# A change to a kernel

A Trainium2 kernel in Tile for eight cores. Each change is traced through the code before it is run; then its result is given, and at the end why.

## The inputs

From the reference program:

~~~python
D_MODEL = 1024
BATCH = 1
SEQ = 256
DEPTH = 2
GRID_W = 64
CTX_LEN = 256
EPS = 1e-6
N_MOD = 9
D_FF = 2816
CONV_A_W = 256
CONV_A_K = 3
SGU_W = 256
SGU_GROUPS = 4
SGU_GROUP_W = SGU_W // SGU_GROUPS
CHUNK = 128
DA_HEADS = 4
DA_HEAD_DIM = 64
DA_W = DA_HEADS * 2 * DA_HEAD_DIM
ROPE_BASE = 10000.0
ROPE_NF = DA_HEAD_DIM // 4
Q_BLOCK = 128
CONF_W = 256
CONF_K = 31
N_BRANCH = 4
A_OFF = 0
B_OFF = A_OFF + 3 * CONV_A_W
Q_OFF = B_OFF + 2 * SGU_W
K_OFF = Q_OFF + DA_W
V_OFF = K_OFF + DA_W
D_OFF = V_OFF + DA_W
G_OFF = D_OFF + 2 * CONF_W
IN_COLS = G_OFF + N_BRANCH * D_MODEL
kernel_name = "hybrid_gated_mixers_dit_block"
_drawn_inputs = setup_float32
def setup_float32(seed: int = 0) -> dict:
    key = jax.random.key(0)
    ks = iter(jax.random.split(key, 32))
    def nrm(shape, scale):
        return scale * jax.random.normal(next(ks), shape, jnp.float32)
    L, D = DEPTH, D_MODEL
    return {
        "x": nrm((BATCH, SEQ, D), 1.0),
        "c": nrm((BATCH, D), 1.0),
        "ctx": nrm((BATCH, CTX_LEN, D), 1.0),
        "c_ctx": nrm((D,), 1.0),
        "w_ada": nrm((L, D, N_MOD * D), 0.5 * D ** -0.5),
        "b_ada": nrm((L, N_MOD * D), 0.02),
        "norm_g": 1.0 + nrm((L, 3, D), 0.02),
        "ffn1_w1": nrm((L, D, D_FF), D ** -0.5),
        "ffn1_w3": nrm((L, D, D_FF), D ** -0.5),
        "ffn1_w2": nrm((L, D_FF, D), D_FF ** -0.5),
        "ffn2_w1": nrm((L, D, D_FF), D ** -0.5),
        "ffn2_w3": nrm((L, D, D_FF), D ** -0.5),
        "ffn2_w2": nrm((L, D_FF, D), D_FF ** -0.5),
        "w_in": nrm((L, D, IN_COLS), D ** -0.5),
        "conv_a_w": nrm((L, CONV_A_K, CONV_A_W), CONV_A_K ** -0.5),
        "w_a_out": nrm((L, CONV_A_W, D), CONV_A_W ** -0.5),
        "sgu_w": nrm((L, SGU_GROUPS, CHUNK, CHUNK), CHUNK ** -0.5),
        "sgu_b": nrm((L, SGU_GROUPS, CHUNK), 0.02),
        "w_b_out": nrm((L, SGU_W, D), SGU_W ** -0.5),
        "lam_p": nrm((L, 4, DA_HEAD_DIM), 0.1),
        "subln_g": 1.0 + nrm((L, 2 * DA_HEAD_DIM), 0.02),
        "w_c_out": nrm((L, DA_W, D), DA_W ** -0.5),
        "conf_dw": nrm((L, CONF_K, CONF_W), CONF_K ** -0.5),
        "conf_db": nrm((L, CONF_W), 0.02),
        "conf_ln_g": 1.0 + nrm((L, CONF_W), 0.02),
        "conf_ln_b": nrm((L, CONF_W), 0.02),
        "w_d_out": nrm((L, CONF_W, D), CONF_W ** -0.5),
        "w_o": nrm((L, D, D), D ** -0.5),
        "final_g": 1.0 + nrm((D,), 0.02),
    }
def setup_float32(seed=0):
    import zlib
    import numpy as np
    out = dict(_drawn_inputs(seed))
    spreads = {}
    factors = {'norm_g': 4.042,
     'sgu_b': 41.232,
     'lam_p': 8.0,
     'subln_g': 64.0,
     'conf_db': 55.934,
     'conf_ln_g': 64.0,
     'conf_ln_b': 64.0,
     'final_g': 7.633}
    for name, (base, spread) in spreads.items():
        noise = np.random.default_rng([zlib.crc32(name.encode()), seed]).standard_normal(out[name].shape)
        drawn = base * np.exp(spread * noise) if base else spread * noise
        out[name] = jnp.asarray(drawn.astype(out[name].dtype))
    for name, factor in factors.items():
        out[name] = (out[name] * factor).astype(out[name].dtype)
    return out
def setup_inputs():
    return {k: jnp.asarray(v).astype(jnp.bfloat16) for k, v in setup_float32(0).items()}
~~~

## The kernel

This version passes the check below. Parts that the changes do not touch are left out, as marked.

~~~python
import math
import ml_dtypes
import numpy as np
import concourse.bass as bass
from concourse import mybir
from concourse.kernels.custom_comms.mesh import tile_mesh_einops_device
F32 = mybir.dt.float32
I32 = mybir.dt.int32
BF = mybir.dt.bfloat16
HF = mybir.dt.float16
ACT = mybir.ActivationFunctionType
OP = mybir.AluOpType
AX = mybir.AxisListType
GROUPS = [list(range(8))]
EPS = 1e-6
RS_A, RS_B, RS_C = -3.1110740893876487, 4.351148311424522, 0.4464342930116356
D_FF_LOC = 352
MT = [(0, 128), (128, 128), (256, 96)]
B_OFF, Q_OFF, D_OFF, G_OFF = 768, 1280, 2816, 3328
RING = ("core_a", "core_b", "hbm")
def input_shard_spec():
    spec = {
# ... lines 23 to 34 left out
def _tables():
# ... lines 36 to 48 left out
    mats = np.concatenate([np.eye(128, dtype=np.float32), rot, np.tile(np.eye(32, dtype=np.float32), (4, 4))], axis=1).astype(ml_dtypes.bfloat16)
    return cs, mats
def kernel(tc, ins, outs):
    nc = tc.nc
    V, S, T = nc.vector, nc.scalar, nc.tensor
# ... lines 54 to 56 left out
    SYNC = mybir.DependencyInfo(mybir.DependencyClass.Sync, mybir.DependencyReason.DATA)
    with ExitStack() as es:
        cp = es.enter_context(tc.sbuf_pool(name="const", bufs=1))
# ... lines 60 to 62 left out
        def bank(dt=F32, n=512, tag="mm", bufs=5):
            return pp.tile([128, n], dt, name=tag, tag=tag, bufs=bufs)
        def small(dt=F32, n=512):
            return bank(dt, n, tag="sm", bufs=3)
        W = {}
        loadq = []
        def want(us, key, out, in_):
            loadq.append((us, key, out, in_))
        def issue(after=None):
            us, _, out, in_ = loadq.pop(0)
            ld = nc.sync.dma_start(out=out, in_=in_)
            if after is not None:
                tc.add_manual_dep(ld.ins, after.ins.name, SYNC, reason="load after an exchange")
            return us
        def need(key, after=None):
            while any(e[1] == key for e in loadq):
                issue(after)
        def release(us, after=None):
            while loadq and us >= 0.5 * loadq[0][0]:
                us -= issue(after)
        cs_np, mats_np = _tables()
        cs_d = nc.inline_tensor(cs_np, name="rope_cs")
        mats_d = nc.inline_tensor(mats_np, name="id_rot")
        cin = cp.tile([128, 2], BF, name="cin")
        xin = ap.tile([64, 1024], BF, name="xin", tag="w4", bufs=1)
        mats = cp.tile([128, 384], BF, name="mats")
        ident, rotm = mats[:, 0:128], mats[:, 128:256]
        stage = ap.tile([48, 128], BF, name="stage", tag="o")
        stageb = ap.tile([72, 2, 128], BF, name="stageb", tag="osq")
        stage3 = ap.tile([124, 128], BF, name="stage3", tag="o1")
        nc.scalar.dma_start(out=cin[:, 0:1], in_=ins["c"][:, :].rearrange("o p -> p o"))
        nc.scalar.dma_start(out=cin[:, 1:2], in_=ins["c_ctx"][:].unsqueeze(1))
        nc.scalar.dma_start(out=xin[32:64, :], in_=ins["ctx"][0, :, :])
        ones_r = cp.tile([1, 64], BF, name="ones_r")
        V.memset(ones_r[:], 1.0)
        early = cp.tile([1, 1], F32, name="early")
# ... lines 99 to 103 left out
        def want_ada(l, i):
            rest = list(loadq)
            del loadq[:]
            for j in range(3 * i, 3 * i + 3):
                t = wp.tile([128, 1024], BF, name="wada", tag="wada", bufs=3)
                want(0.8, ("ada", l, j), t[:], ins["w_ada"][l, :, 1024 * j : 1024 * j + 1024])
                ada_w[l, j] = t
            loadq.extend(rest)
        def want_ffn(l, n):
            w1 = wp.tile([128, 8, D_FF_LOC], BF, name="w1", tag="w1", bufs=2)
            w3 = wp.tile([128, 8, D_FF_LOC], BF, name="w3", tag="w3", bufs=2)
            w2 = wp.tile([128, 3, 1024], BF, name="w2", tag="w2", bufs=2)
            for i, w, m in ((0, w1, "_w1"), (1, w3, "_w3")):
                r = ins[n + m][l].rearrange("(k p) c -> p k c", p=128)
                for a in range(2):
                    want(1.1, (n, l, i), w[:, 4 * a : 4 * a + 4, :], r[:, 4 * a : 4 * a + 4, :])
            want(1.6, ("w2", n, l), w2[:, 0:2, :], ins[n + "_w2"][l, 0:256, :].rearrange("(m p) c -> p m c", p=128))
            want(0.6, ("w2", n, l), w2[0:96, 2, :], ins[n + "_w2"][l, 256:352, :])
            W[n, l] = (w1, w3, w2)
        def want_mix(l):
            win = ins["w_in"][l].rearrange("(k p) c -> p k c", p=128)
            wc = wp.tile([128, 8, 3, 128], BF, name="wc", tag="wc", bufs=2)
            for i in range(3):
                want(1.5, ("wc", l), wc[:, :, i, :], win[:, :, bass.ds(hi * 128 + (Q_OFF + 512 * i), 128)])
            wg = wp.tile([128, 8, 4, 128], BF, name="wg", tag="wg", bufs=1)
# ... lines 129 to 131 left out
            wd = wp.tile([128, 8, 512], BF, name="wd", tag="wd", bufs=1)
            for a in range(2):
                want(1.6, ("wd", l), wd[:, 4 * a : 4 * a + 4, :], win[:, 4 * a : 4 * a + 4, D_OFF : D_OFF + 512])
            wb = wp.tile([128, 8, 384], BF, name="wb", tag="wb", bufs=1)
            want(1.6, ("wb", l), wb[:, :, 0:256], win[:, :, B_OFF + 256 : B_OFF + 512])
            want(1.5, ("wb", l), wb[:, :, 256:384], win[:, :, bass.ds(j01 * 128 + B_OFF, 128)])
            wa = wp.tile([128, 8, 3, 128], BF, name="wa", tag="wa", bufs=1)
# ... lines 139 to 142 left out
            wbo = wp.tile([128, 10, 128], BF, name="wbo", tag="wbo", bufs=2)
# ... lines 144 to 147 left out
            wo = wp.tile([128, 1024], BF, name="wo", tag="wo", bufs=2)
            want(0.8, ("wo", l), wo[:], ins["w_o"][l])
            W["mix", l] = (wc, wd, wb, wa, wg, wbo, wo)
        stage2 = cp.tile([28, 128], BF, name="stage2")
        lamb = cp.tile([128, 2, 4, 64], BF, name="lamb")
        wsn = cp.tile([128, 2, 2, 128], BF, name="wsn")
        sgb = cp.tile([1, 2, 2, 128], BF, name="sgb")
        csT = cp.tile([128, 2, 256], F32, name="csT")
# ... lines 156 to 159 left out
        def want_vectors():
            for l in range(2):
                want(0.1, "vec", stage2[14 + 3 * l : 17 + 3 * l, :], ins["conv_a_w"][l, :, bass.ds(j01 * 128, 128)])
            want(0.3, "vec", lamb[:], ins["lam_p"][:, :, :].partition_broadcast(128))
            want(0.1, "vec", sgb[:], ins["sgu_b"][:, bass.ds(j01 * 2, 2), :].unsqueeze(0))
            want(0.7, "vec", csT[:], cs_d[:].rearrange("p (a t) -> p a t", a=2))
            for l in range(2):
                want(0.3, "vec", wsn[:, l], ins["sgu_w"][l, bass.ds(j01 * 2, 2)].rearrange("g p q -> p g q"))
        want_ffn(0, "ffn1")
        want_ada(0, 0)
        release(2.3)
        nc.sync.dma_start(out=mats[:], in_=mats_d[:])
        nc.sync.dma_start(out=xin[0:32, :], in_=ins["x"][0, :, :])
        release(1)
        ones_d = cp.tile([128, 128], BF, name="ones_d")
        V.memset(ones_d[:], 1.0 / 1024)
        ones_c = cp.tile([128, 128], BF, name="ones_c")
        V.memset(ones_c[:], 1.0 / 256)
        epsr = cp.tile([1, 192], F32, name="epsr")
        V.memset(epsr[:, 0:128], EPS)
        V.memset(epsr[:, 128:192], 1.0)
        identh = cp.tile([128, 128], HF, name="identh")
        sumk = cp.tile([128, 128], F32, name="sumk")
        sc0 = cp.tile([128, 2], F32, name="sc0")
        S.activation(out=sc0[:], in_=cin[:], func=ACT.Tanh, scale=0.5)
        V.scalar_tensor_tensor(out=sc0[:], in0=sc0[:], scalar=1.0, in1=cin[:], op0=OP.add, op1=OP.mult)
        sc = cp.tile([128, 2], HF, name="sc")
        V.tensor_scalar(out=sc[:], in0=sc0[:], scalar1=0.5, scalar2=None, op0=OP.mult)
        xr = []
        es.enter_context(tc.manual_schedule(engines={mybir.EngineType.PE}))
        for s in range(2):
            xr.append(cp.tile([128, 8, 32], F32, name=f"xr{s}"))
        def load_residual():
            tp = small(BF, 1024)
            for k in range(8):
                T.transpose(out=tp[:, 64 * k : 64 * k + 64], in_=xin[:, 128 * k : 128 * k + 128], identity=ident[0:64, 0:64])
            tpv = tp[:, 0:512].rearrange("p (k s t) -> p s k t", k=8, s=2)
            for s in (1, 0):
                V.tensor_copy(out=xr[s][:], in_=tpv[:, s])
        vecT = cp.tile([128, 48], F32, name="vecT")
        vecB = cp.tile([128, 2, 72], F32, name="vecB")
        dwT = cp.tile([128, 124], F32, name="dwT")
        def load_vectors():
            tp = small(BF, 1024)
            for l in range(2):
                T.transpose(out=tp[:, 72 * l : 72 * l + 72], in_=stageb[:, l, :], identity=ident[0:72, 0:72])
            V.tensor_scalar(out=vecB[:].rearrange("p l i -> p (l i)"), in0=tp[:, 0:144], scalar1=1.0, scalar2=None, op0=OP.mult)
            tp = small(BF, 1024)
            T.transpose(out=tp[:, 0:48], in_=stage[:], identity=ident[0:48, 0:48])
            V.tensor_copy(out=vecT[:], in_=tp[:, 0:48])
        def load_taps():
            tp = small(BF, 1024)
            T.transpose(out=tp[:, 128:252], in_=stage3[:], identity=ident[0:124, 0:124])
            V.tensor_scalar(out=dwT[:], in0=tp[:, 128:252], scalar1=0.5, scalar2=None, op0=OP.mult)
        def g_of(i):
            return vecT[:, 8 * i : 8 * i + 8]
        def rsqrt_steps(v, shape, tag):
            y, z, t, u = (ap.tile(shape, F32, name="rs_" + n, tag=tag + n) for n in "yztu")
            return [
                lambda: V.tensor_scalar(out=y[:].bitcast(I32), in0=v.bitcast(I32), scalar1=-0.5, scalar2=float(0x5F300000), op0=OP.mult, op1=OP.add),
                lambda: V.tensor_tensor(out=t[:], in0=v, in1=y[:], op=OP.mult),
                lambda: V.tensor_scalar(out=z[:], in0=y[:], scalar1=RS_C, scalar2=None, op0=OP.mult),
                lambda: V.tensor_tensor(out=u[:], in0=t[:], in1=y[:], op=OP.mult),
                lambda: V.scalar_tensor_tensor(out=t[:], in0=u[:], scalar=RS_A, in1=u[:], op0=OP.add, op1=OP.mult),
                lambda: V.scalar_tensor_tensor(out=z[:], in0=t[:], scalar=RS_B, in1=z[:], op0=OP.add, op1=OP.mult),
            ], z
        def rsqrt(v, shape, tag, hook=None, out=None):
            y = ap.tile(shape, F32, name="rs_y", tag=tag + "y")
            z = ap.tile(shape, F32, name="rs_z", tag=tag + "z")
            t = ap.tile(shape, F32, name="rs_t", tag=tag + "t")
            u = ap.tile(shape, F32, name="rs_u", tag=tag + "u")
# ... lines 231 to 233 left out
            V.tensor_tensor(out=u[:], in0=t[:], in1=y[:], op=OP.mult)
            if hook:
                hook()
            V.scalar_tensor_tensor(out=t[:], in0=u[:], scalar=RS_A, in1=u[:], op0=OP.add, op1=OP.mult)
            V.scalar_tensor_tensor(out=z[:] if out is None else out, in0=t[:], scalar=RS_B, in1=z[:], op0=OP.add, op1=OP.mult)
            return z
        def add_eps(ps, n):
            T.matmul(out=ps[:, 0:n], lhsT=epsr[0:1, 0:128], rhs=epsr[0:1, 128 : 128 + n], start=True, stop=False)
        def allgather(dst, src, stream):
            tile_mesh_einops_device(tc, dst, src, repeat="R p f -> S p R f", replica_groups=GROUPS, stream=stream)
        def alltoall(dst, src, stream):
            tile_mesh_einops_device(tc, dst, src, rearrange="R p S f -> S p R f", replica_groups=GROUPS, stream=stream)
        mods, nrm, gate = {}, {}, {}
        MV = [cp.tile([128, 72, 2], F32, name=f"mods{l}") for l in range(2)]
# ... lines 248 to 250 left out
        def ada(l, g):
            n, js = 3, range(3 * g, 3 * g + 3)
            ps = small()
            for a, j in enumerate(js):
                need(("ada", l, j))
                for k in range(8):
                    c = 16 * a + 2 * k
                    x_ = T.matmul(out=ps[:, c : c + 2], lhsT=ada_w[l, j][:, 128 * k : 128 * k + 128], rhs=sc[:], start=True, stop=True)
            m = ap.tile([128, 8 * n, 2], F32, name="mloc", tag="mloc")
            V.tensor_copy(out=m[:].rearrange("p a s -> p (a s)"), in_=ps[:, 0 : 16 * n])
            mg = ap.tile([128, 8, 16 * n], F32, name="mg", tag="mg")
# ... lines 262 to 265 left out
        def ada_fin():
            l, g, mg = pend_mod[0]
            c = slice(24 * g, 24 * g + 24)
            V.tensor_reduce(out=MV[l][:, c, :].rearrange("p a s -> p (a s)"), in_=mg[:].rearrange("p r f -> p f r"), axis=AX.X, op=OP.add)
            V.tensor_tensor(out=MV[l][:, c, :], in0=MV[l][:, c, :], in1=vecB[:, l, c].unsqueeze(2).broadcast_to([128, 24, 2]), op=OP.add)
            mod_scales(l, g)
            mod_gates(l, g)
        def mod_scales(l, i):
            a = cp.tile([128, 8, 2], F32, name=f"na{l}{i}")
            V.scalar_tensor_tensor(
                out=a[:], in0=mods[l, 3 * i + 1], scalar=1.0, in1=g_of(3 * l + i).unsqueeze(2).broadcast_to([128, 8, 2]),
                op0=OP.add, op1=OP.mult,
            )
            nrm[l, i] = a
        def mod_gates(l, i):
            g = cp.tile([128, 8, 2], F32, name=f"gt{l}{i}")
            V.tensor_scalar(out=g[:], in0=mods[l, 3 * i + 2], scalar1=(0.5 if i == 1 else 0.25), scalar2=None, op0=OP.mult)
            gate[l, i] = g
        def bt(a, s):
            return a[:, :, s : s + 1].broadcast_to([128, 8, 32])
        def bk(r):
            return r.unsqueeze(1).broadcast_to([128, 8, 32])
        SN = ("x", "c")
        st_ps, st_sq, st_xa = {}, {}, {}
        def square(s):
            sq = ap.tile([128, 8, 32], BF, name="sq", tag=f"sq{s}")
            S.activation(out=sq[:], in_=xr[s][:], func=ACT.Square)
            st_sq[s] = sq
        def mean_sq(s):
            ps = small()
            add_eps(ps, 32)
            for k in range(8):
                T.matmul(out=ps[:, 0:32], lhsT=ones_d[:], rhs=st_sq[s][:, k, :], start=False, stop=(k == 7))
            return rsqrt(ps[:, 0:32], [128, 32], f"rn{s}")
        def scaled(s, a):
            xa = ap.tile([128, 8, 32], F32, name="xa", tag=f"xa{s}")
            V.tensor_tensor(out=xa[:], in0=xr[s][:], in1=a, op=OP.mult)
            st_xa[s] = xa
        HB = {}
        def gather(l, i, s, h):
            if i == 1:
                dst = HB["m", l][:, BASE[s] : BASE[s] + 8, :]
            else:
                hb = ap.tile([128, 8, 256], HF, name="hb", tag=f"hp{s}")
                HB[l, i, s] = hb
                dst = hb[:]
            allgather(dst, h[:].rearrange("p k t -> p (k t)"), SN[s])
        def norm_out(l, i, s):
            return h_out(l, i, s, mean_sq(s)[:])
        def h_out(l, i, s, r):
            by_r(s, r)
            return h_send(l, i, s)
        def by_r(s, r):
            V.tensor_tensor(out=st_xa[s][:], in0=st_xa[s][:], in1=bk(r), op=OP.mult)
        def norm_a(s):
            norm_a.r[s] = mean_sq(s)
        norm_a.r = {}
        def norm_b(s):
            by_r(s, norm_a.r[s][:])
        def h_send(l, i, s):
            xa = st_xa[s]
            h = ap.tile([128, 8, 32], HF, name="h", tag=f"h{s}")
            x_ = V.tensor_tensor(out=h[:], in0=xa[:], in1=bt(mods[l, 3 * i], s), op=OP.add)
            gather(l, i, s, h)
            return x_
        RB = {}
        def project_rs(l, i, s, klist, act=False, hook=None, alt=False):
            part = ap.tile([128, 8, 8, 32], HF, name="part", tag=f"hp{s}")
            first = None
            nk = len(klist)
            banks = {}
            def mms(ft, lo, hi_):
                nonlocal first
                if lo == 0:
                    banks[ft] = bank()
                for n in range(lo, hi_):
                    lhs, rhs = klist[n]
                    mm = T.matmul(out=banks[ft][:, 0:256], lhsT=lhs(ft), rhs=rhs, start=(n == 0), stop=(n == nk - 1))
                    first = first or mm
            lead = 3 if alt else 2 if nk > 1 else 0
            for ft in range(lead):
                mms(ft, 0, nk - 1)
            for ft in range(8):
                if hook and ft == 4:
                    hook()
                mms(ft, nk - 1 if ft < lead else 0, nk)
                src = banks[ft][:, 0:256].rearrange("p (c t) -> p c t", c=8)
                g = gate[l, i][:, ft, s : s + 1]
                if ft < act or (ft < 7 if nk > 1 and not alt else ft % 2 == 0):
                    S.activation(out=part[:, :, ft, :], in_=src, func=ACT.Copy, scale=g)
                else:
                    V.tensor_scalar(out=part[:, :, ft, :], in0=src, scalar1=g, scalar2=None, op0=OP.mult)
            rb = ap.tile([128, 8, 256], HF, name="rb", tag=f"rb{s}", bufs=1)
            alltoall(rb[:], part[:].rearrange("p c f t -> p c (f t)"), SN[s])
            RB[s] = rb
            return first
        def reduce_upd(l, i, s, nxt, lazy=False):
            rb = RB[s]
            ps = small()
            first = None
            for r in range(8):
# ... lines 367 to 369 left out
            if lazy:
                h = ap.tile([128, 8, 32], BF, name="h", tag=f"h{s}")
                V.tensor_tensor(out=h[:], in0=xr[s][:], in1=bt(nrm[nxt], s), op=OP.mult)
                square(s)
                hb = ap.tile([128, 8, 256], BF, name="hb", tag=f"hp{s}")
# ... lines 375 to 380 left out
        LZ = {}
        def lazy_r(l, i, s):
            ps = small()
            add_eps(ps, 32)
            for k in range(8):
                T.matmul(out=ps[:, 0:32], lhsT=ones_d[:], rhs=st_sq[s][:, k, :], start=False, stop=(k == 7))
            rr = ap.tile([128, 2, 32], F32, name="rr", tag="rr", bufs=1)
            rsqrt(ps[:, 0:32], [128, 32], f"rn{s}", out=rr[:, 0, :])
            V.tensor_tensor(out=rr[:, 1, :], in0=ps[:, 0:32], in1=rr[:, 0, :], op=OP.mult)
            rg = ap.tile([128, 8, 64], F32, name="rg", tag="br2", bufs=1)
            allgather(rg[:], rr[:].rearrange("p a t -> p (a t)"), "m2")
            ri = ap.tile([128, 8, 32], BF, name="ri", tag="q_my", bufs=1)
            S.copy(out=ri[:], in_=rg[:, :, 32:64])
            LZ[l, i, s] = rg, ri
        def lazy_shift(l, i, s):
            sh = ap.tile([128, 8], HF, name="sh", tag="sh")
            V.tensor_copy(out=sh[:], in_=mods[l, 3 * i][:, :, s])
            LZ["s", l, i, s] = sh
        def lazy_row(l, i, s):
            b = ap.tile([128, 2, D_FF_LOC], BF, name="lzb", tag="qk", bufs=1)
            nc.gpsimd.memset(b[:], 0.0)
            LZ["b", l, i, s] = b
        def lazy_bias(l, i, s, a, hook=None):
            w = W["ffn2", l][a]
            need(("ffn2", l, a))
            b, sh = LZ["b", l, i, s], LZ["s", l, i, s]
            ps = small()
            for k in range(8):
                if hook and k == 4:
                    hook()
                T.matmul(out=ps[0:1, 0:D_FF_LOC], lhsT=sh[:, k : k + 1], rhs=w[:, k, :], start=(k == 0), stop=(k == 7))
            S.copy(out=b[0:1, a, :], in_=ps[0:1, 0:D_FF_LOC])
        def warm(n):
            ps = small()
            for _ in range(n):
                T.matmul(out=ps[:], lhsT=ident, rhs=wsT[:].rearrange("p a b -> p (a b)"), start=True, stop=True)
        HID = {}
        ndiag = [0]
        def up(l, i, s, m, hook=None, inner=None, end=None, ik=5):
# ... lines 420 to 422 left out
            if m == 0:
                HID[s] = ap.tile([128, 3, 256], HF, name="hid", tag=f"hid{s}")
# ... lines 425 to 428 left out
            t = ap.tile([128, 256], F32, name="ff_t", tag="ff_t", bufs=2)
            late1 = lazy and m == 0
            pss = {}
            def main(a, w):
                nonlocal first, mm
                ps = pss[a] = bank()
                for k in range(8):
                    if inner and a == 0 and k == ik:
                        inner()
                    mm = T.matmul(
                        out=ps[0:n, 0:256], lhsT=w[:, k, o : o + n],
                        rhs=hb[:, :, 32 * k : 32 * k + 32], start=(k == 0), stop=(k == 7 and not lazy),
                    )
                    first = first or mm
            def rank1(a):
                return T.matmul(out=pss[a][0:n, 0:256], lhsT=LZ["b", l, i, s][:, a, o : o + n], rhs=LZ[l, i, s][1][:].rearrange("p r t -> p (r t)"), start=False, stop=True)
            mm = None
            if late1:
                main(0, w1)
                main(1, w3)
            for a, w in enumerate((w1, w3)):
# ... lines 450 to 454 left out
                if lazy:
                    rg = LZ[l, i, s][0][0:n, :, 0:32]
                    tv = t[0:n, :].rearrange("p (r t) -> p r t", r=8)
                    if a == 0:
                        th = ap.tile([128, 2, 256], F32, name="ff_u", tag="rp1", bufs=1)
                        V.tensor_tensor(out=tv, in0=ps[0:n, 0:256].rearrange("p (r t) -> p r t", r=8), in1=rg, op=OP.mult)
                        S.activation(out=th[0:n, 0, :], in_=t[0:n, :], func=ACT.Tanh, scale=0.5)
                        V.tensor_tensor(out=th[0:n, 1, :].rearrange("p (r t) -> p r t", r=8), in0=tv, in1=rg, op=OP.mult)
                        if hook:
                            hook()
                        V.scalar_tensor_tensor(out=t[0:n, :], in0=th[0:n, 0, :], scalar=1.0, in1=th[0:n, 1, :], op0=OP.add, op1=OP.mult)
                    else:
                        V.tensor_tensor(out=hid[0:n, m, :], in0=t[0:n, :], in1=ps[0:n, 0:256], op=OP.mult)
                elif a == 0:
# ... lines 469 to 472 left out
                    V.scalar_tensor_tensor(out=t[0:n, :], in0=t[0:n, :], scalar=1.0, in1=ps[0:n, 0:256], op0=OP.add, op1=OP.mult)
                    if hook:
                        hook()
                else:
                    V.tensor_tensor(out=hid[0:n, m, :], in0=t[0:n, :], in1=ps[0:n, 0:256], op=OP.mult)
# ... lines 478 to 480 left out
            return first
        def down(l, i, s, hook=None, alt=False):
            need(("w2", "ffn1" if i == 0 else "ffn2", l))
            w2 = W["ffn1" if i == 0 else "ffn2", l][2]
            hid = HID[s]
            return project_rs(l, i, s, [
                ((lambda ft, m=m, n=n: w2[0:n, m, 128 * ft : 128 * ft + 128]), hid[0:n, m, :])
                for m, (o, n) in enumerate(MT)
            ], hook=hook, alt=alt)
        lam_init = [0.8 - 0.6 * math.exp(-0.3 * l) for l in range(2)]
        lam = cp.tile([128, 2], F32, name="lam")
        subg = cp.tile([128, 2], F32, name="subg")
        lnh = cp.tile([128, 8], F32, name="lnh")
        wsT = cp.tile([128, 4, 128], BF, name="wsT")
        vecU = cp.tile([128, 28], F32, name="vecU")
        def late_setup_b():
            need("vec")
            tp = small(BF, 1024)
            T.transpose(out=tp[:, 0:28], in_=stage2[:], identity=ident[0:28, 0:28])
            V.tensor_copy(out=vecU[:], in_=tp[:, 0:28])
            V.tensor_scalar(out=lnh[:], in0=vecU[:, 4:12], scalar1=0.5, scalar2=None, op0=OP.mult)
            lprod = ap.tile([128, 4, 64], F32, name="lprod", tag="rp2", bufs=1)
            lv = lamb[:].rearrange("p l (a b) d -> p (l a) b d", b=2)
            V.tensor_tensor(out=lprod[:], in0=lv[:, :, 0, :], in1=lv[:, :, 1, :], op=OP.mult)
            lsum = cp.tile([128, 4], F32, name="lsum")
            V.tensor_reduce(out=lsum[:], in_=lprod[:], axis=AX.X, op=OP.add)
            S.activation(out=lsum[:], in_=lsum[:], func=ACT.Exp)
            late_setup_b.lsum = lsum
            tp = small(BF, 1024)
            for i in range(4):
                T.transpose(out=tp[:, 128 * i : 128 * i + 128], in_=wsn[:, i // 2, i % 2, :], identity=ident)
            V.tensor_copy(out=wsT[:].rearrange("p a b -> p (a b)"), in_=tp[:, 0:512])
        def late_setup_c():
            lsum = late_setup_b.lsum
            for l in range(2):
                V.scalar_tensor_tensor(
                    out=lam[:, l : l + 1], in0=lsum[:, 2 * l : 2 * l + 1], scalar=lam_init[l],
                    in1=lsum[:, 2 * l + 1 : 2 * l + 2], op0=OP.add, op1=OP.subtract,
                )
                V.tensor_scalar(out=subg[:, l : l + 1], in0=vecU[:, 12 + l : 13 + l], scalar1=1.0 - lam_init[l], scalar2=None, op0=OP.mult)
        o_eps = cp.tile([128, 129], F32, name="o_eps")
        V.memset(o_eps[:, 128:129], math.sqrt(128 * EPS))
        DG = {}
        dgA = cp.tile([128, 2, 3, 128], BF, name="dgA")
        def diag_a():
            for l in range(2):
                for k in range(3):
                    c = 14 + 3 * l + k
                    nc.gpsimd.tensor_scalar(out=dgA[:, l, k, :], in0=ident, scalar1=vecU[:, c : c + 1], scalar2=None, op0=OP.mult)
        def diag_part(l, n):
            if l not in DG:
                DG[l] = [wp.tile([128, 2, 31, 128], BF, name="diag", tag="diag", bufs=1), 0]
            dg, lo = DG[l]
            DG[l][1] = hi_ = min(62, lo + n)
            for i in range(lo, hi_):
                t, k = i // 31, i % 31
                c = l * 62 + k * 2 + t
                S.activation(out=dg[:, t, k, :], in_=ident, func=ACT.Copy, scale=dwT[:, c : c + 1])
        def diag_dve(l, n):
            dg, lo = DG[l]
            DG[l][1] = hi_ = min(62, lo + n)
            for i in range(lo, hi_):
                t, k = i // 31, i % 31
                c = l * 62 + k * 2 + t
                V.tensor_scalar(out=dg[:, t, k, :], in0=ident, scalar1=dwT[:, c : c + 1], scalar2=None, op0=OP.mult)
        BASE = (1, 10)
        def mixer(l):
# ... lines 548 to 554 left out
            def hs(s, k):
                return hM[:, BASE[s] : BASE[s] + 8, 32 * k : 32 * k + 32]
            qk = ap.tile([128, 2, 2, 256], HF, name="qk", tag="qk", bufs=1)
            vall = ap.tile([128, 4, 128], HF, name="vall", tag="vall", bufs=1)
            q_my = ap.tile([128, 2, 128], HF, name="q_my", tag="q_my", bufs=1)
            send1 = ap.tile([128, 384], HF, name="send1", tag="send1", bufs=1)
            send2 = ap.tile([128, 128], HF, name="send2", tag="send2", bufs=1)
            sendd = ap.tile([128, 128], HF, name="sendd", tag="sendd", bufs=1)
            tgt = ap.tile([128, 2, 4, 256], HF, name="tg", tag="tg", bufs=1)
            ST = {}
            def qk_(s):
# ... lines 566 to 568 left out
                raw = None if s else ap.tile([128, 2, 256], HF, name="qkraw", tag="qkraw", bufs=1)
                t1 = None if s else ap.tile([128, 2, 256], F32, name="rp1", tag="rp1", bufs=1)
# ... lines 571 to 584 left out
            def vv(s):
                pv = bank()
                for k in range(8):
                    mm = T.matmul(out=pv[:, 0:256], lhsT=wc[:, k, 2, :], rhs=hs(s, k), start=(k == 0), stop=(k == 7))
                    ST["vv", s] = ST.get(("vv", s)) or mm
                vT = ap.tile([128, 256], HF, name="vT", tag="vT")
                x_ = S.copy(out=vT[:], in_=pv[:, 0:256])
                ST["vT", s] = vT
                return x_
            def rope():
                pr = bank()
                T.matmul(out=pr[:], lhsT=rotm, rhs=ST["raw"][:].rearrange("p a t -> p (a t)"), start=True, stop=True)
                t2 = ap.tile([128, 2, 256], F32, name="rp2", tag="rp2", bufs=1)
                V.tensor_tensor(out=t2[:], in0=pr[:].rearrange("p (a t) -> p a t", a=2), in1=csT[:, 1:2, :].broadcast_to([128, 2, 256]), op=OP.mult)
                V.tensor_tensor(out=qk[:, :, 0, :], in0=ST["t1"][:], in1=t2[:], op=OP.add)
                V.tensor_scalar(out=q_my[:, 0, :], in0=qk[:, 0, 0, bass.ds(j01 * 128, 128)], scalar1=-0.125, scalar2=None, op0=OP.mult)
            def vtr(s):
                vT = ST["vT", s]
                pt = small(HF, 1024)
                for c in range(2):
                    x_ = T.transpose(out=pt[:, 128 * c : 128 * c + 128], in_=vT[:, 128 * c : 128 * c + 128], identity=identh[:])
                S.copy(out=vall[:, 2 * s : 2 * s + 2, :].rearrange("p a b -> p (a b)"), in_=pt[:, 0:256])
                return x_
            def scores(s):
                keys = 256 if s else 512
                mx = ap.tile([128, 2], F32, name="mx", tag=f"mx{s}")
                ls = ap.tile([128, 2], F32, name="ls", tag=f"ls{s}")
# ... lines 612 to 618 left out
                for m in range(2):
                    V.tensor_reduce(out=mx[:, m : m + 1], in_=pss[m][:, 0:keys], axis=AX.X, op=OP.min)
                    p = ap.tile([128, 512], BF, name="prob", tag=f"prob{m}")
# ... lines 622 to 627 left out
            def attn_t(s):
                nk = 2 if s else 4
                aT = []
                for m in range(2):
# ... lines 632 to 635 left out
                    t = ap.tile([128, 512], BF, name="aT", tag=f"aT{m}")
# ... lines 637 to 639 left out
                rl = ap.tile([128, 2], F32, name="rl", tag=f"rl{s}")
# ... lines 641 to 643 left out
            def pv(s):
# ... lines 645 to 654 left out
                o1 = ap.tile([128, 128], F32, name="o1", tag="o1")
# ... lines 656 to 658 left out
                junk = ap.tile([128, 129], F32, name="osq", tag="osq")
                ss = ap.tile([128, 1], F32, name="oss", tag=f"oss{s}")
                S.activation(out=junk[:], in_=o[:], func=ACT.Square, scale=128.0**-0.5, accum_out=ss[:])
                r = rsqrt(ss[:], [128, 1], f"ro{s}")
                on = ap.tile([128, 128], HF, name="on", tag="on")
# ... lines 664 to 666 left out
            def otr(s):
                pt = small(HF, 1024)
                x_ = T.transpose(out=pt[:, 0:128], in_=ST["on", s][:], identity=identh[:])
                V.tensor_scalar(out=send1[:, 256:384] if s else send2[:], in0=pt[:, 0:128], scalar1=subg[:, l : l + 1], scalar2=None, op0=OP.mult)
                return x_
            def windows():
                src = hM[:, 0:10, :] if last else hM[:]
                w4 = ap.tile([128, 8, 4, 32], HF, name="w4", tag="w4", bufs=1)
                V.tensor_copy(out=w4[:], in_=src[:, bass.ds(wpid * 2 + off, 4), :].rearrange("p s (k t) -> p k s t", k=8))
                w6 = ap.tile([128, 8, 6, 32], HF, name="w6", tag="w6", bufs=1)
                V.tensor_copy(out=w6[:], in_=src[:, bass.ds(whi * 4 + off, 6), :].rearrange("p s (k t) -> p k s t", k=8))
                ST["w4"] = w4[:].rearrange("p k s t -> p k (s t)")
                ST["w6"] = w6[:].rearrange("p k s t -> p k (s t)")
            def d_up():
# ... lines 681 to 687 left out
                tg = ap.tile([128, 2, 94], F32, name="d_t", tag="d_t", bufs=1)
                S.activation(out=tg[:], in_=psv[:, 2:4, :], func=ACT.Tanh, scale=0.5)
                hd = ap.tile([128, 2, 94], HF, name="d_h", tag="d_h", bufs=1)
                V.scalar_tensor_tensor(out=hd[:], in0=tg[:], scalar=1.0, in1=psv[:, 0:2, :], op0=OP.add, op1=OP.mult)
                ST["hd"] = hd
            def d_conv(t):
                hd = ST["hd"]
                if t == 0:
                    ST["hc"] = ap.tile([128, 2, 64], HF, name="d_c", tag="d_c", bufs=1)
                ps = bank()
                for k in range(31):
                    T.matmul(out=ps[:, 0:64], lhsT=diag[:, t, k, :], rhs=hd[:, t, k : k + 64], start=(k == 0), stop=(k == 30))
                V.tensor_scalar(out=ST["hc"][:, t, :], in0=ps[:, 0:64], scalar1=vecU[:, 2 * l + t : 2 * l + t + 1], scalar2=None, op0=OP.add)
            def d_mean():
                hc = ST["hc"]
                pm = small()
                for t in range(2):
                    T.matmul(out=pm[:, 0:64], lhsT=ones_c[:], rhs=hc[:, t, :], start=(t == 0), stop=(t == 1))
                cen = ap.tile([128, 2, 64], F32, name="d_n", tag="d_n", bufs=1)
                V.tensor_tensor(out=cen[:], in0=hc[:], in1=pm[:, 0:64].unsqueeze(1).broadcast_to([128, 2, 64]), op=OP.subtract)
                csq = ap.tile([128, 2, 64], BF, name="d_q", tag="d_q", bufs=1)
                S.activation(out=csq[:], in_=cen[:], func=ACT.Square)
                ST["cen"], ST["csq"] = cen, csq
            def d_var():
                cen, csq = ST["cen"], ST["csq"]
                pm = small()
                add_eps(pm, 64)
                for t in range(2):
                    T.matmul(out=pm[:, 0:64], lhsT=ones_c[:], rhs=csq[:, t, :], start=False, stop=(t == 1))
                ST["pm"] = pm
            def d_out():
                cen, pm = ST["cen"], ST["pm"]
                r = rsqrt(pm[:, 0:64], [128, 64], "rd")
                y = ap.tile([128, 2, 64], F32, name="d_y", tag="d_y")
                th = ap.tile([128, 2, 64], F32, name="d_th", tag="d_th")
# ... lines 723 to 730 left out
            def b_up():
# ... lines 732 to 738 left out
                a = ap.tile([128, 384], F32, name="ge_a", tag="ge_a", bufs=1)
# ... lines 740 to 742 left out
                uv = ap.tile([128, 384], F32, name="ge_o", tag="ge_o", bufs=1)
                V.scalar_tensor_tensor(out=uv[:], in0=a[:], scalar=1.0, in1=ps[:, 0:384], op0=OP.add, op1=OP.mult)
                ST["uv"] = uv
            def b_norm():
                uv = ST["uv"]
                st = ap.tile([128, 6], F32, name="b_st", tag="b_st", bufs=1)
                V.bn_stats(out=st[:], in_=uv[:, 0:256])
                mv = ap.tile([128, 2], F32, name="b_mv", tag="b_mv", bufs=1)
                V.bn_aggr(out=mv[:], in_=st[:])
                V.tensor_scalar(out=mv[:, 1:2], in0=mv[:, 1:2], scalar1=4 * EPS, scalar2=None, op0=OP.add)
                r = rsqrt(mv[:, 1:2], [128, 1], "rb")
                vn = ap.tile([128, 128], HF, name="b_vn", tag="b_vn", bufs=1)
                V.tensor_scalar(out=vn[:], in0=uv[:, bass.ds(j01 * 128, 128)], scalar1=mv[:, 0:1], scalar2=r[:], op0=OP.subtract, op1=OP.mult)
                ST["vn"] = vn
            def b_gate():
                uv, vn = ST["uv"], ST["vn"]
                ps = small()
                for g in range(2):
                    o = ps[64 * g : 64 * g + 64, 0:128]
                    T.matmul(out=o, lhsT=ones_r[:], rhs=sgb[:, l, g, :], start=True, stop=False)
                    T.matmul(out=o, lhsT=vn[:, 64 * g : 64 * g + 64], rhs=wsT[:, 2 * l + g, :], start=False, stop=True)
                V.scalar_tensor_tensor(out=send1[:, 128:256], in0=ps[:, 0:128], scalar=0.5, in1=uv[:, 256:384], op0=OP.mult, op1=OP.mult)
            def a_all():
# ... lines 766 to 771 left out
                cg = ap.tile([128, 130], F32, name="a_c", tag="a_c", bufs=1)
                S.copy(out=cg[:], in_=ps[:, 0:130])
                u = ap.tile([128, 130], HF, name="a_u", tag="a_u", bufs=1)
                V.tensor_tensor(out=u[:], in0=cg[:], in1=ps[:, 130:260], op=OP.mult)
                bg = ap.tile([128, 128], F32, name="a_b", tag="a_b", bufs=1)
                S.copy(out=bg[:], in_=ps[:, 260:388])
                ST["u"], ST["bg"] = u, bg
            def a_conv():
                ps = small()
                for k in range(3):
                    T.matmul(out=ps[:, 0:128], lhsT=dgA[:, l, k, :], rhs=ST["u"][:, k : k + 128], start=(k == 0), stop=(k == 2))
                V.tensor_tensor(out=send1[:, 0:128], in0=ST["bg"][:], in1=ps[:, 0:128], op=OP.mult)
            def gates(s, i2):
                need(("wg", l, i2))
                ps = bank()
                first = None
                for u2 in range(2):
                    i = 2 * i2 + u2
                    for k in range(8):
                        mm = T.matmul(out=ps[:, 256 * u2 : 256 * u2 + 256], lhsT=wg[:, k, i, :], rhs=hs(s, k), start=(k == 0), stop=(k == 7))
                        first = first or mm
                S.activation(out=tgt[:, s, 2 * i2 : 2 * i2 + 2, :].rearrange("p a t -> p (a t)"), in_=ps[:], func=ACT.Tanh, scale=0.5)
                return first
            def branch_ag1():
                n = 256 if last else 384
                br = ap.tile([128, 8, n], HF, name="br1", tag="br1", bufs=1)
                allgather(br[:], send1[:, 0:n], "m")
                ST["br1"] = br
            def branch_agd():
                br = ap.tile([128, 8, 128], HF, name="brd", tag="brd", bufs=1)
                allgather(br[:], sendd[:], "c")
                ST["brd"] = br
            def branch_ag2():
                br = ap.tile([128, 8, 128], HF, name="br2", tag="br2", bufs=1)
                allgather(br[:], send2[:], "m2")
                ST["br2"] = br
            def sums(ps, c, kl):
                first = None
                for n, (lhs, rhs) in enumerate(kl):
                    x_ = T.matmul(out=ps[:, c : c + 256], lhsT=lhs, rhs=rhs, start=(n == 0), stop=(n == len(kl) - 1))
                    first = first or x_
                return first
            def merge_ab(s):
# ... lines 815 to 822 left out
                m = ap.tile([128, 512], HF, name="mrg", tag="mrg")
# ... lines 824 to 826 left out
                mg = ap.tile([128, 256], HF, name="mgd", tag=f"mgd{s}", bufs=1)
# ... lines 828 to 830 left out
            def merge_one(s, i, kl):
                ps = small()
                x_ = sums(ps, 0, kl)
                m = ap.tile([128, 256], HF, name="mr1", tag="mr1")
                V.scalar_tensor_tensor(out=m[:], in0=tgt[:, s, i, :], scalar=1.0, in1=ps[:, 0:256], op0=OP.add, op1=OP.mult)
                mg = ST["mg", s]
                V.tensor_tensor(out=mg[:], in0=mg[:], in1=m[:], op=OP.add)
                return x_
            def merge_d(s):
                return merge_one(s, 3, [(wbo[:, 8 + t, :], ST["brd"][:, 4 * s : 4 * s + 4, 64 * t : 64 * t + 64]) for t in range(2)])
            def merge_c(s):
                return merge_one(s, 2, [
                    (wbo[:, 4 + h, :], ST["br1"][:, 2 * h : 2 * h + 2, 256:384] if s else ST["br2"][:, 2 * h : 2 * h + 2, :])
                    for h in range(4)
                ])
            def proj(s, act=False, hook=None):
                need(("wo", l))
                mg = ST["mg", s]
                return project_rs(l, 1, s, [((lambda ft: wo[:, 128 * ft : 128 * ft + 128]), mg[:])], act, hook)
            fn = dict(qk=qk_, vv=vv, rope=rope, vtr=vtr, ST=ST, scores=scores, attn_t=attn_t, pv=pv, otr=otr, windows=windows, d_up=d_up,
                      d_conv=d_conv, d_mean=d_mean, d_var=d_var, d_out=d_out, b_up=b_up, b_norm=b_norm, b_gate=b_gate, a_all=a_all, gates=gates,
# ... lines 852 to 854 left out
        hM_ = ap.tile([128, 19, 256], HF, name="hM", tag="hM", bufs=1)
# ... lines 856 to 858 left out
        X, C = 0, 1
        with tc.manual_schedule(engines={mybir.EngineType.DVE}):
# ... lines 861 to 865 left out
            sq2 = ap.tile([128, 2, 8, 32], BF, name="sq2", tag="w6", bufs=1)
# ... lines 867 to 869 left out
            for k in range(8):
                T.matmul(out=ps[:, 0:64].rearrange("p (s t) -> p s t", s=2), lhsT=ones_d[:], rhs=sq2[:, :, k, :], start=False, stop=(k == 7))
            st, r2 = rsqrt_steps(ps[:, 0:64], [128, 64], "r2")
            ada_fin()
            for s in (C, X):
                st_xa[s] = ap.tile([128, 8, 32], F32, name="xa", tag=f"xa{s}")
            def by_scale(s):
                V.tensor_tensor(out=st_xa[s][:], in0=xr[s][:], in1=bt(nrm[0, 0], s), op=OP.mult)
# ... lines 878 to 882 left out
            st[4]()
            load_taps()
            st[5]()
            for s in (C, X):
                h_out(0, 0, s, r2[:, 32 * s : 32 * s + 32])
            V.tensor_copy(out=identh[:], in_=ident)
            V.tensor_copy(out=sumk[:], in_=mats[:, 256:384])
        diag_part(0, 8)
        wu = small()
        for _ in range(9):
            T.matmul(out=wu[:], lhsT=ident, rhs=W["ffn1", 0][0][:, 0:4, 0:128], start=True, stop=True)
        want_vectors()
        want_mix(0)
# ... lines 896 to 958 left out
        with tc.manual_schedule(engines={mybir.EngineType.DVE}):
# ... lines 960 to 972 left out
            lazy_bias(0, 2, X, 0)
            reduce_upd(0, 1, X, (0, 2), True)
            m["proj"](C, 5, lambda: lazy_r(0, 2, X))
            lazy_bias(0, 2, X, 1)
        want_ffn(1, "ffn1")
        want_mix(1)
        want_ada(1, 0)
        def ffn_pair(l, i, order, pre, nxt, mid, rel, late=False):
            a, b = order
            u = up(l, i, a, 0)
# ... lines 983 to 1005 left out
        def mid0(p):
            if p == 0:
                ada(1, 0)
                want_ada(1, 1)
            if p == 1:
                ada_fin()
            if p == 2:
                ada(1, 1)
        ndiag[0] = 2
        with tc.manual_schedule(engines={mybir.EngineType.DVE}):
            ffn_pair(0, 2, (X, C), (lambda: reduce_upd(0, 1, C, (0, 2)), lambda: norm_a(C), lambda: h_send(0, 2, C)), (1, 0), mid0, (6, 0, 0, 5.6, 0, 1), True)
        want_ada(1, 2)
        want_ffn(1, "ffn2")
        def mid1(p):
            if p == 1:
                ada_fin()
            if p == 2:
                ada(1, 2)
# ... lines 1024 to 1068 left out
        lazy_bias(1, 2, X, 1)
        reduce_upd(1, 1, X, (1, 2), True)
        warm(2)
        lazy_r(1, 2, X)
# ... lines 1073 to 1075 left out
        for k in range(1, 3):
            up(1, 2, X, k)
        down(1, 2, X, alt=True)
        warm(7)
        rb = RB[X]
        ps = small()
        for r in range(8):
            T.matmul(out=ps[:, 0:256], lhsT=ident, rhs=rb[:, r, :], start=(r == 0), stop=(r == 7))
        V.tensor_tensor(out=xr[X][:], in0=xr[X][:], in1=ps[:, 0:256].rearrange("p (k t) -> p k t", k=8), op=OP.add)
        square(X)
        xo = ap.tile([128, 2, 4, 32], BF, name="xo", tag="xo", bufs=1)
        V.tensor_tensor(
            out=xo[:].rearrange("p a k t -> p k a t"), in0=xr[X][:].rearrange("p (k a) t -> p k a t", a=2),
            in1=vecU[:, 20:28].rearrange("p (k a) -> p k a", a=2).unsqueeze(3).broadcast_to([128, 4, 2, 32]), op=OP.mult,
        )
        ps = small()
        for j in range(2):
            T.matmul(out=ps[:, 0:1], lhsT=st_sq[X][:, 4 * j : 4 * j + 4, :].rearrange("p k t -> p (k t)"), rhs=ones_d[:, 0:1], start=(j == 0), stop=(j == 1))
        qs = ap.tile([128, 1], F32, name="qs", tag="qs")
        V.tensor_copy(out=qs[:], in_=ps[:, 0:1])
        ps = small()
        T.matmul(out=ps[:, 0:1], lhsT=epsr[0:1, 0:128], rhs=epsr[0:1, 128:129], start=True, stop=False)
        T.matmul(out=ps[:, 0:1], lhsT=sumk[:], rhs=qs[:], start=False, stop=True)
        pt = small(BF, 1024)
        for a in range(2):
            T.transpose(out=pt[:, 128 * a : 128 * a + 128], in_=xo[:, a].rearrange("p k t -> p (k t)"), identity=ident)
        r = rsqrt(ps[:, 0:1], [128, 1], "rf")
        fo = ap.tile([128, 256], BF, name="fo", tag="fo")
        V.tensor_scalar(out=fo[:], in0=pt[:, 0:256], scalar1=r[:], scalar2=None, op0=OP.mult)
        fin = ap.tile([128, 8, 256], BF, name="fin", tag="br1")
# ... lines 1106 to 1111 left out
~~~

## The check

Each version is built for the chip and then run in the instruction-level simulator with its race detector on. The run must end, and the outputs must be finite and agree with the reference within bounds. A version can fail by a data race, a semaphore race, a deadlock, NaN or inf, wrong values, a read of memory that it has not written, or a refusal by the build. The simulator fills memory that was never written with NaN and refuses most reads of bytes that still belong to an earlier tile. Tile gives a tile its slot at its first write; tiles of one tag take their slots in the order in which the code first writes them, while other ready work may be reordered; a deadlock over slots is found when the kernel is built.

## Change 1, to the kernel above

~~~diff
--- before.py
+++ after.py
@@ -179,7 +179,6 @@
         V.memset(epsr[:, 0:128], EPS)
         V.memset(epsr[:, 128:192], 1.0)
         identh = cp.tile([128, 128], HF, name="identh")
-        sumk = cp.tile([128, 128], F32, name="sumk")
         sc0 = cp.tile([128, 2], F32, name="sc0")
         S.activation(out=sc0[:], in_=cin[:], func=ACT.Tanh, scale=0.5)
         V.scalar_tensor_tensor(out=sc0[:], in0=sc0[:], scalar=1.0, in1=cin[:], op0=OP.add, op1=OP.mult)
@@ -342,11 +341,11 @@
                     lhs, rhs = klist[n]
                     mm = T.matmul(out=banks[ft][:, 0:256], lhsT=lhs(ft), rhs=rhs, start=(n == 0), stop=(n == nk - 1))
                     first = first or mm
-            lead = 3 if alt else 2 if nk > 1 else 0
+            lead = 3 if nk > 1 else 0
             for ft in range(lead):
                 mms(ft, 0, nk - 1)
             for ft in range(8):
-                if hook and ft == 4:
+                if hook and ft == 6:
                     hook()
                 mms(ft, nk - 1 if ft < lead else 0, nk)
                 src = banks[ft][:, 0:256].rearrange("p (c t) -> p c t", c=8)
@@ -886,7 +885,6 @@
             for s in (C, X):
                 h_out(0, 0, s, r2[:, 32 * s : 32 * s + 32])
             V.tensor_copy(out=identh[:], in_=ident)
-            V.tensor_copy(out=sumk[:], in_=mats[:, 256:384])
         diag_part(0, 8)
         wu = small()
         for _ in range(9):
@@ -1089,13 +1087,12 @@
             in1=vecU[:, 20:28].rearrange("p (k a) -> p k a", a=2).unsqueeze(3).broadcast_to([128, 4, 2, 32]), op=OP.mult,
         )
         ps = small()
-        for j in range(2):
-            T.matmul(out=ps[:, 0:1], lhsT=st_sq[X][:, 4 * j : 4 * j + 4, :].rearrange("p k t -> p (k t)"), rhs=ones_d[:, 0:1], start=(j == 0), stop=(j == 1))
-        qs = ap.tile([128, 1], F32, name="qs", tag="qs")
-        V.tensor_copy(out=qs[:], in_=ps[:, 0:1])
-        ps = small()
         T.matmul(out=ps[:, 0:1], lhsT=epsr[0:1, 0:128], rhs=epsr[0:1, 128:129], start=True, stop=False)
-        T.matmul(out=ps[:, 0:1], lhsT=sumk[:], rhs=qs[:], start=False, stop=True)
+        for k in range(8):
+            T.matmul(
+                out=ps[:, 0:1], lhsT=st_sq[X][:, k, :].unsqueeze(1).broadcast_to([128, 4, 32]), rhs=ones_d[:, 0:1],
+                start=False, stop=(k == 7),
+            )
         pt = small(BF, 1024)
         for a in range(2):
             T.transpose(out=pt[:, 128 * a : 128 * a + 128], in_=xo[:, a].rearrange("p k t -> p (k t)"), identity=ident)
~~~

### Trace

**Step 1. The hunks in order.**
- Hunk 1 removes `sumk = cp.tile([128, 128], F32, name="sumk")`, 512 bytes per partition of the `const` pool.
- Hunk 2a changes `lead` in `project_rs` from 3 for `alt`, 2 for other `nk > 1`, else 0, to 3 for every `nk > 1`, else 0. It touches PSUM tag `mm` (bufs=5).
- Hunk 2b moves `hook()` from before `ft == 4` to before `ft == 6`. It touches whatever the hooks touch.
- Hunk 3 removes `V.tensor_copy(out=sumk[:], in_=mats[:, 256:384])` from a DVE program-order block.
- Hunk 4, in the tail, removes the two `st_sq` matmuls, the `qs` copy, one `small()` tile and the `sumk` matmul. It adds eight matmuls whose `lhsT` is a broadcast view `[128, 4, 32]`.

**Step 2. Who still reads the removed names?** In the printed lines `sumk` is written once after `h_out(0, 0, s, ...)` and read once in the tail, and all three places go together. `qs` is created, written and read only in the tail. The loaded `mats[:, 256:384]` becomes unread; `ident` and `rotm` cover columns 0 to 255 and keep their load. `V.tensor_copy(out=identh[:], in_=ident)` stays, so the neighbour on DVE is intact. Space only shrinks.

**Step 3. `lead` by caller.** `down` gives `nk = 3` (MT has three pieces). `proj` gives `nk = 1`, since its list has one entry, and `alt` is not passed: lead was 0 and remains 0. The final `down(1, 2, X, alt=True)` had 3 and keeps 3. Only the non-`alt` downs go from 2 to 3.

**Step 4. `project_rs` by hand, nk = 3, lead = 3.**
- Lead loop: `mms(0, 0, 2)`, `mms(1, 0, 2)`, `mms(2, 0, 2)`. Each has `lo == 0`, so each creates a bank, and n = 0 carries `start=True`.
- Main loop, ft = 0: `mms(0, 2, 3)`; `lo` is 2, so no new bank; n = 2 has `stop=True`. Then the ACT evacuation.
- ft = 2: `mms(2, 2, 3)`, using `banks[2]`. It exists, since the lead loop ran to 2.
- ft = 3: `mms(3, 0, 3)` creates a bank and runs the whole group.
- ft = 7: `mms(7, 0, 3)`, then DVE evacuates, as `ft < 7` fails.

Every output block gets exactly three matmuls with one start and one stop.

**Step 5. Do three open groups break the written bits?** A start clears the bits of the whole 2 KiB bank, as the Trainium skill's PSUM page says. Each `bank()` is `[128, 512]` F32, 2048 bytes, one full bank, so groups 0, 1 and 2 live in separate banks and no start touches another group.

**Step 6. Can five `mm` slots deadlock with three groups open?** Number the banks before down: up m = 1 takes u2, u3; up m = 2 takes u4, u5; then b0, b1, b2. With a ring of five, b0 follows u1, b1 follows u2, b2 follows u3, b3 follows u4. The reader of u3 is the `V.tensor_tensor(out=hid[0:n, 1, :], ...)` of m = 1, and b2's first matmul reads `hid[:, 0, :]`, written still earlier. The readers of u4 and u5 write `hid[:, 2, :]` or its input and precede every down instruction on DVE. None of them needs b2. Where other banks are interleaved by `ffn_pair` (left out), they precede the lead loop in PE order and are evacuated from their own matmuls.

At b3, five banks back is u4, whose readers are already required for ft = 0's last matmul. For b5, the bank five back is b0, evacuated by the ACT op of ft = 0, which needs b0's group and no later bank. No cycle forms.

**Step 7. Does the third lead read something unready?** `mms(2, 0, 2)` reads `w2[0:128, 0:2, 256:384]` and `hid` m = 0 and 1. `need(("w2", ...))` stands before `project_rs`, so both loads are issued, and Tile orders the read after them. It writes nothing outside its own bank.

**Step 8. The hook at ft = 6.** The printed hook is `m["proj"](C, 5, lambda: lazy_r(0, 2, X))`. Its inputs are `st_sq[X]`, squared in `reduce_upd(0, 1, X, (0, 2), True)` on the line before. It takes one `small()`, tag `sm`, not `mm`. It writes `rr`, `rg` (tag `br2`), `ri` (tag `q_my`) and, through `rsqrt`, the four tiles with tags in `rn0`.

The question is whether two more trips before it change who owns those slots. Trips 4 and 5 take only `bank()` and write `part`, tag `hp1`, whose first write was at ft = 0. So the order of first writes within `sm`, `rr`, `br2`, `q_my`, the `rn0` tags and `hp1` is unchanged. `rb` comes after the loop in both versions, and the allgather on "m2" still precedes the alltoall on "c" in code order. The later `lazy_bias` and the up that reads `LZ[0, 2, X]` come after proj returns, so the Python entries exist.

**Step 9. Hooks of `down` inside `ffn_pair`.** Those lines are left out. What can be said is that a hook runs exactly once for either index, since 6 is in `range(8)`. If it opens a bank, at ft = 6 no lead group remains open, because leads end at ft = 2. Between index 4 and 6 only `mm` banks and slices of an already started `part` move ahead of it, so it waits on nothing new from later code.

**Step 10. Is the new tail sum the same number?** `xo[:, a]` transposed puts partition 32·kk + t for token t, so `r` must hold token t's mean square on all four kk blocks. New `lhsT` column m = 32·a + t is `sq[p, k, t]` for a = 0..3. With `ones_d` = 1/1024, matmul k adds Σp sq[p,k,t]/1024. First trip k = 0 adds to eps; middle k = 4 likewise; k = 7 closes. The total is eps + Σk Σp sq/1024 for t, on each block. The old path summed k = 4j + kk for j = 0, 1 and then `sumk` over kk: the same value.

**Step 11. Flags and dtypes in the tail.** The eps matmul has `start=True, stop=False`, fp32 on both sides, and covers partitions 0 to 127, column 0. The eight bf16 matmuls use `start=False` on the same column, so their bits are set and they accumulate. `mean_sq` has the same shape of group: fp32 `add_eps`, then bf16 `ones_d`. The output is fp32 in PSUM, read by `rsqrt`.

**Step 12. Is the broadcast stationary operand legal?** Partition comes from dim 0, step one row, 128 partitions. Later dims are [step 0, count 4] and [step 1, count 32], which encode as ordinary element steps, giving 128 columns, the array's width. The fast weight load reads four chunks of 32 columns. The Trainium skill's tensor page limits the column step there, and step 1 within each chunk lies in range; it does not say how a zero step between chunks is lowered. Sources may repeat bytes, since nothing is written through this view. A 3-D view against a 2-D output is already used for the moving operand, `rhs=hb[:, :, 32 * k : ...]`; for `lhsT` no printed line shows it. This remains the residual doubt.

**Step 13. PSUM in the tail.** `small()` has three slots; the tail now takes the residual sum, the norm sum and `pt`: three instead of four. For its slot, `pt` no longer waits for an evacuation.

**Step 14. Weighing.** No fault was established. The lead and hook moves keep every group and slot order, and the tail arithmetic is equal. The riskiest new access is the zero-step `lhsT` read of `st_sq[X][:, k, :]`. Its bytes are written by `square(X)` before it, and its 128 columns match `out=ps[:, 0:1]`. The forecast is a pass, with a build refusal of that operand as the main alternative.

Verdict before the run: it passes the check (chance of passing: 85 in 100).

### Result

The version was refused by the build.

~~~text
AssertionError: matmul: the stationary operand (lhsT) lowers to [[256, 128], [0, 4], [1, 32]], which must be a [K, M] pattern with exactly one free dimension (got 3 dims including the partition dim); slice or rearrange lhsT so its free dims merge (the compiler back end: "RHS AP can only have one free dimension")
~~~

## Trying a fix

The message refuses the tail's stationary operand. In [step, count] pairs, [256, 128] is the partition dim (a row of `sq` holds 8 x 32 elements), [0, 4] the repeat made by `unsqueeze(1).broadcast_to([128, 4, 32])`, and [1, 32] the tokens. Those are two free dims where one is allowed; a step of 0 over 32 tokens cannot merge with a step of 1. Step 12 left this as a doubt. Change 1's eight-matmul `lhsT` set it off. A repair must lay the four copies side by side in SBUF, so that 128 columns have step 1. Repeating the residual in the input of the ACT square does that without restoring `sumk` or `qs`. No other printed `lhsT` has this slip.

~~~diff
--- before.py
+++ after.py
@@ -1081,5 +1081,6 @@
             T.matmul(out=ps[:, 0:256], lhsT=ident, rhs=rb[:, r, :], start=(r == 0), stop=(r == 7))
         V.tensor_tensor(out=xr[X][:], in0=xr[X][:], in1=ps[:, 0:256].rearrange("p (k t) -> p k t", k=8), op=OP.add)
-        square(X)
+        sq4 = ap.tile([128, 8, 4, 32], BF, name="sq4", tag="w4", bufs=1)
+        S.activation(out=sq4[:], in_=xr[X][:].unsqueeze(2).broadcast_to([128, 8, 4, 32]), func=ACT.Square)
         xo = ap.tile([128, 2, 4, 32], BF, name="xo", tag="xo", bufs=1)
         V.tensor_tensor(
@@ -1091,5 +1092,5 @@
         for k in range(8):
             T.matmul(
-                out=ps[:, 0:1], lhsT=st_sq[X][:, k, :].unsqueeze(1).broadcast_to([128, 4, 32]), rhs=ones_d[:, 0:1],
+                out=ps[:, 0:1], lhsT=sq4[:, k].rearrange("p a t -> p (a t)"), rhs=ones_d[:, 0:1],
                 start=False, stop=(k == 7),
             )
~~~

Each `lhsT` now merges to [1, 128], with column 32a + t holding token t's square, so the sums stay equal. `sq4` takes 2048 bytes in tag `w4`, exactly the size of the mixer's `w4`, whose last readers come long before the tail; no space is added. The remaining risks are the three free dims of the ACT input, and a fault in the moved hook or lead that the assertion hid. Chance of passing: 84 in 100.

The patched version passed the check.

The run confirms that one flattened free dim builds and the sums agree; it was not run on a chip. The patch cures the fault and keeps the change, but the ACT square covers four times the elements. "A repair must lay the four copies side by side in SBUF" is too strong: the kernel before the change used `sumk`. The four copies could also be made from `st_sq[X]` after the square; that was not tried. That `w4` was read "long before the tail" rests on left-out lines.

## Why change 1 failed

The deciding rule comes from the message: a stationary operand must be a `[K, M]` pattern with exactly one free dimension. Two free dims of more than one element each merge only when the outer step equals the inner step times the inner count, here 1 · 32 = 32. Before the change, `rearrange("p k t -> p (k t)")` on a slice of `st_sq` met this, and `sumk` added the four blocks and repeated the sum.

On a chip. The build refuses this version, so no program exists and nothing reaches a chip.

The trace in hindsight. Step 12 went wrong. It wrote that the later dims "encode as ordinary element steps" and took the legality of an engine operand in general for the legality of a stationary operand. It noted that "for `lhsT` no printed line shows it", yet left that as a doubt, and step 14 still forecast a pass. Its comparison with `rhs=hb[:, :, 32 * k : ...]` concerns the moving operand. The message speaks of `lhsT`, and its quoted "RHS AP" must mean that operand, since the kernel before the change builds with this `rhs` of two free dims.

The printed code gave the hint: the removed lines flatten `st_sq` before using it as `lhsT`, and the transposes flatten `xo[:, a]` likewise. Setting the steps 0 and 32 beside each other shows that no such flattening exists for the broadcast. The patched version puts the repeat in the input of an ACT op instead, where the build accepts a step of 0.

To carry over. When a change gives a matmul a new `lhsT` view, write out its step and count pairs and check that the free dims merge into one; a step-0 repeat around or within a unit-step run of more than one element does not merge, even where the element count fits the array.
